# A change to a kernel

A Trainium2 kernel in Tile. Each change is traced through the code before it is run; then its result is given, and at the end why.

## The inputs

From the reference program:

~~~python
D_MODEL = 1024
BATCH = 1
SEQ = 128
DEPTH = 2
DEC_BATCH = 1
DEC_SEQ = 1024
PAST_LEN = 128
GRID_W = 64
HEAD_DIM = 64
ROPE_BASE = 10000.0
N_EVEN = (DEPTH + 1) // 2
N_ODD = DEPTH // 2
MIX_WIDTH = D_MODEL
A_HEADS = D_MODEL // 128
A_KV_HEADS = A_HEADS // 4
A_GROUP = A_HEADS // A_KV_HEADS
A_WIDTH = A_HEADS * HEAD_DIM
A_KV_WIDTH = A_KV_HEADS * HEAD_DIM
WINDOW = 128
BLOCK = 128
B_HEADS = D_MODEL // 128
B_WIDTH = B_HEADS * HEAD_DIM
DECAY_LORA = 64
AAA_LORA = 64
B_SHIFT_WIDTH = 3 * B_WIDTH + DECAY_LORA + AAA_LORA
C_HEADS = D_MODEL // 128
C_QK_DIM = 64
C_V_DIM = 2 * C_QK_DIM
C_WIDTH = C_HEADS * C_V_DIM
EVEN_IN = A_WIDTH + 2 * A_KV_WIDTH + A_WIDTH + B_SHIFT_WIDTH + B_WIDTH
ODD_IN = 2 * (C_HEADS * 2 * C_QK_DIM) + C_WIDTH + C_WIDTH
NORM_EPS = 1e-6
RWKV_LN_EPS = 64e-5
SUBLN_EPS = 1e-5
NEG_INF = -1e30
kernel_name = "hybrid_diffusion_prefix_step"
F32 = jnp.float32
~~~

The reference program's inputs, by name, type and shape:

~~~text
x_prompt: float32 [1, 128, 1024]
x_sample: float32 [1, 1024, 1024]
cache_a_k: float32 [1, 1, 128, 2, 64]
cache_a_v: float32 [1, 1, 128, 2, 64]
state_rwkv: float32 [1, 1, 2, 8, 64, 64]
cache_c_k: float32 [1, 1, 128, 8, 128]
cache_c_v: float32 [1, 1, 128, 8, 128]
c: float32 [1, 1024]
c_ctx: float32 [1024]
ada_w: float32 [2, 1024, 3072]
ada_b: float32 [2, 3072]
norm_pre: float32 [2, 1024]
norm_post: float32 [2, 1024]
w_out: float32 [2, 1024, 1024]
even_w_in: float32 [1, 1024, 3456]
a_sink: float32 [1, 8]
b_mu: float32 [1, 1664]
b_w0: float32 [1, 2, 512]
b_w2: float32 [1, 2, 64, 512]
b_a0: float32 [1, 2, 512]
b_a2: float32 [1, 2, 64, 512]
b_kk: float32 [1, 512]
b_ka: float32 [1, 512]
b_rk: float32 [1, 512]
b_ln_w: float32 [1, 512]
b_ln_b: float32 [1, 512]
odd_w_in: float32 [1, 1024, 4096]
c_lq1: float32 [1, 64]
c_lk1: float32 [1, 64]
c_lq2: float32 [1, 64]
c_lk2: float32 [1, 64]
c_subln: float32 [1, 128]
~~~

## The kernel

This version passes the check below. Parts that the changes do not touch are left out, as marked.

~~~python
import math
from contextlib import ExitStack
import numpy as np
import concourse.bass as bass
import concourse.tile as tile
from concourse import mybir
from concourse._compat import with_exitstack
F32 = mybir.dt.float32
F32R = mybir.dt.float32r
I32 = mybir.dt.int32
AF = mybir.ActivationFunctionType
ALU = mybir.AluOpType
AX = mybir.AxisListType
PSUM = bass.MemoryType.PSUM
DRAM = bass.MemoryType.DRAM
P = 128
D = 1024
KT = D // P
NT = 9
TOK = NT * P
THIRD = 384
# ... lines 22 to 33 left out
def rope_tables():
# ... lines 35 to 37 left out
    row = (t // 64).astype(np.float32)[:, None] * inv[None]
# ... lines 39 to 71 left out
def layout(a):
# ... lines 73 to 115 left out
    g["lora"] = w2.transpose(0, 2, 1, 3).reshape(P, 2, 512)
    return {n: np.ascontiguousarray(v) for n, v in g.items()}
# ... lines 118 to 120 left out
def hybrid_step(ctx: ExitStack, tc: tile.TileContext, I, O, stop=99):
    nc = tc.nc
    PE, VE, AE, GE, SP = nc.tensor, nc.vector, nc.scalar, nc.gpsimd, nc.sync
    def behind(ins, others):
        for o in others:
            if o is not None:
                tc.add_manual_dep(ins.ins, o.ins.name, mybir.DependencyInfo(
                    mybir.DependencyClass.NoSync, mybir.DependencyReason.DATA), reason="order")
    def space(name, bufs, **kw):
        return tc.tile_pool(name=name, bufs=bufs, reuse_waits="tile", **kw)
    uid = [0]
    def tl(pool, shape, tag, dt=F32, bufs=None):
        uid[0] += 1
        kw = {} if bufs is None else {"bufs": bufs}
        return pool.tile(list(shape), dt, tag=tag, name=f"{tag}_{uid[0]}", **kw)
    cp = ctx.enter_context(space("cp", 1))
    dp = ctx.enter_context(tc.tile_pool(name="dp", bufs=1, space=DRAM))
    prm = tl(cp, [P, NPRM], "prm")
    cst = tl(cp, [P, NKEEP], "cst")
    SP.dma_start(prm, I["prm"])
    SP.dma_start(cst, I["cst"][:, :NKEEP])
# ... lines 142 to 148 left out
    def load_cst(pool, *names):
        a, b = CST[names[0]][0], sum(CST[names[-1]])
        c = tl(pool, [P, b - a], f"cst{names[0]}", bufs=1)
        SP.dma_start(c, I["cst"][:, a:b])
        return [c[:, CST[n][0] - a:sum(CST[n]) - a] for n in names]
    rope_view = lambda c: c.rearrange("p (s t d) -> p s t d", s=2, t=8)
    def zipped(a, na, b, nb):
        x = y = 0
        while a is not None or b is not None:
            if b is None or (a is not None and x * nb <= y * na):
                x += 1
                if next(a, 0) == 0:
                    a = None
                    continue
            else:
                y += 1
                if next(b, 0) == 0:
                    b = None
                    continue
            yield
    def after(*works):
# ... lines 170 to 175 stand in the diff
    def some(work, n):
        for _ in range(n):
            if work is not None and next(work, 0) == 0:
                return
            yield
    def silu2(pool, x, out, tag="sge"):
        e = tl(pool, [P, x.shape[1]], tag, bufs=2)
        AE.activation(e, x, AF.Tanh, scale=0.5)
        VE.scalar_tensor_tensor(out, e, 1.0, x, op0=ALU.add, op1=ALU.mult)
    def rsqrt(pool, v):
        n = v.shape[1]
        y, t = tl(pool, [P, n], f"rsy{n}", bufs=2), tl(pool, [P, n], f"rst{n}", bufs=2)
        VE.tensor_scalar(t.bitcast(I32), v.bitcast(I32), 1, None, op0=ALU.logical_shift_right)
        VE.tensor_scalar(y.bitcast(I32), t.bitcast(I32), -1, 0x5F3759DF, op0=ALU.mult, op1=ALU.add)
        for _ in range(3):
            VE.tensor_tensor(t, y, y, ALU.mult)
            VE.scalar_tensor_tensor(t, t, -0.5, v, op0=ALU.mult, op1=ALU.mult)
            VE.scalar_tensor_tensor(y, t, 1.5, y, op0=ALU.add, op1=ALU.mult)
        return y
    def load_split(src, hi, lo, n, raw_pool, step=1024):
        for j in range(0, n, step):
# ... lines 197 to 199 left out
            AE.copy(hi[:, j:j + w], raw[:, :w])
            GE.tensor_tensor(lo[:, j:j + w], raw[:, :w], hi[:, j:j + w].bitcast(F32), ALU.subtract)
    sc = tl(cp, [P, 16], "sc")
    cin = pc("c", 0, 16)
    silu2(cp, cin, sc)
    VE.tensor_scalar(sc, sc, 0.5, None, op0=ALU.mult)
    gs = [tl(cp, [P, KT, 2], f"gs{l}") for l in range(2)]
    sh = [tl(cp, [P, KT, 2], f"sh{l}") for l in range(2)]
    gate = [tl(dp, [2, D], f"gate{l}") for l in range(2)]
    for l in range(2):
# ... lines 210 to 222 stand in the diff
            ps = tl(psum, [P, 512], tag)[:, 0:2]
            PE.transpose(ps, row, ident[:2, :2])
            m, j = (c + i) // 8, (c + i) % 8
            b = pc("adab", 24 * l + c + i)
            if m == 0:
                VE.tensor_scalar(sh[l][:, j], ps, b, None, op0=ALU.add)
            elif m == 1:
                VE.tensor_scalar(gs[l][:, j], ps, b, pc("npre", 8 * l + j), op0=ALU.add, op1=ALU.mult)
            else:
                VE.tensor_scalar(gcol[:, l, :, j], ps, b, pc("npost", 8 * l + j), op0=ALU.add, op1=ALU.mult)
            yield
    def mod_gate(l, psum, tag, rows):
        pt = tl(psum, [P, 512], tag)
        PE.transpose(pt[:16, :P], gcol[:, l].rearrange("p r c -> p (r c)"), ident)
        row = rows()[:16, :P]
        VE.tensor_copy(row, pt[:16, :P])
        SP.dma_start(gate[l].rearrange("r (c n) -> (r c) n", n=P), row)
    def sumsq(junk, x, out):
        AE.activation(junk, x, AF.Square, accum_out=out)
    def prenorm_third(l, i, xs, pool, psum, hh, hl):
        ss = tl(pool, [P, 3], "ss")
        for j, x in enumerate(xs):
            sumsq(tl(pool, [P, D], "junk"), x, ss[:, j:j + 1])
        VE.tensor_scalar(ss, ss, 1.0 / D, EPS, op0=ALU.mult, op1=ALU.add)
        rs = rsqrt(pool, ss)
        xn = []
        for j, x in enumerate(xs):
            n = tl(pool, [P, D], "xn", bufs=4)
            VE.tensor_scalar(n, x, rs[:, j:j + 1], None, op0=ALU.mult)
            xn.append(n)
        s = slice(THIRD * i, THIRD * i + THIRD)
        for k in range(KT):
# ... lines 255 to 262 left out
            VE.tensor_tensor(hl[:, k, s], hf, hh[:, k, s].bitcast(F32), ALU.subtract)
    def proj_steps(ps, hh, hl, wh, wl, t, n):
        s = slice(P * t, P * t + P)
        for k in range(KT):
            PE.matmul(ps[:, :n], hh[:, k, s], wh[:, k], start=k == 0, stop=False)
            PE.matmul(ps[:, :n], hh[:, k, s], wl[:, k], start=False, stop=False)
            PE.matmul(ps[:, :n], hl[:, k, s], wh[:, k], start=False, stop=k == KT - 1)
            yield
    def proj_nat(*args):
        for _ in proj_steps(*args):
            pass
    def proj_T(psum, hh, hl, wh, wl, tag="ps"):
        for i in range(3):
            ps = tl(psum, [P, 512], tag)
            s = slice(THIRD * i, THIRD * i + THIRD)
            for k in range(KT):
                PE.matmul(ps[:, :THIRD], wh[:, k], hh[:, k, s], start=k == 0, stop=False)
                PE.matmul(ps[:, :THIRD], wh[:, k], hl[:, k, s], start=False, stop=False)
                PE.matmul(ps[:, :THIRD], wl[:, k], hh[:, k, s], start=False, stop=k == KT - 1)
            yield i, ps
    def weights(pool, src, n, tag, raw_pool, step=1024, bufs=None):
        hi, lo = (tl(pool, [P, KT, n], tag + e, F32R, bufs) for e in "hl")
        load_split(src.rearrange("p k n -> p (k n)"), hi.rearrange("p k n -> p (k n)"),
                   lo.rearrange("p k n -> p (k n)"), KT * n, raw_pool, step)
        return hi, lo
    def rope_apply(pool, rope, ps, n, t, outs):
# ... lines 289 to 292 left out
        if t is None:
            for i, out in enumerate(outs):
                AE.copy(out, twice(ps, i))
# ... lines 296 to 305 left out
                             ALU.mult)
        for i, out in enumerate(outs):
            GE.tensor_tensor(out, twice(a, i), twice(b, i), ALU.add)
    yT0 = tl(dp, [D, TOK], "yT0")
    yT1 = tl(dp, [D, TOK], "yT1")
# ... lines 311 to 316 stand in the diff
    VE.tensor_scalar(nsink, sink, -1.0, None, op0=ALU.mult)
    def dup(ap):
        return ap.rearrange("p (o d) -> p o d", o=1).to_broadcast([ap.shape[0], 2, ap.shape[1]])
    def stack_split(dst, src):
        AE.copy(dst, src)
        VE.tensor_tensor(dst[64:], src[64:], dst[64:].bitcast(F32), ALU.subtract)
    def dup_split(hi, lo, src):
        h2, l2 = (v.rearrange("p (o d) -> p o d", o=2) for v in (hi, lo))
        AE.copy(h2, dup(src))
        VE.tensor_tensor(l2, dup(src), h2.bitcast(F32), ALU.subtract)
    def gate_T(pool, psum, hh, hl, wh, wl, out):
# ... lines 328 to 333 stand in the diff
        GE.memset(pad[:, P + 1:P + 3], 0.0)
        for j, ps in proj_T(psum, hh, hl, *w):
            a = P if j == 0 else 0
            if a:
                AE.copy(pad[:, 1:P + 1], ps[:, :P])
            AE.copy(pad[:, THIRD * j + a + 3:THIRD * j + THIRD + 3], ps[:, a:THIRD])
            yield
        n = TOK + 2
        s, m = tl(pool, [P, n], "bs", bufs=1), tl(pool, [P, n], "bm", bufs=1)
        GE.tensor_tensor(s, pad[:, 0:n], pad[:, 2:n + 2], ALU.add)
        AE.activation(m, pad[:, 1:n + 1], AF.Copy, scale=mu2[:, 0, i:i + 1])
        VE.scalar_tensor_tensor(m, s, mu2[:, 1, i:i + 1], m, op0=ALU.mult, op1=ALU.add)
# ... lines 346 to 351 stand in the diff
        AE.activation(s, m, AF.Square, scale=pc("kk", i - 4))
        at = lambda t: slice(P * t + 2 * (t > 0), P * t + 2 * (t > 0) + P)
        yb = tl(pool, [P, 2 * NT, 64], "yb", bufs=1)
        def norms():
            pss = tl(p_tr, [P, 512], "pt")
            for t in range(NT):
                PE.matmul(pss[:, 2 * t:2 * t + 2], s[:, at(t)], ind, start=True, stop=True)
# ... lines 359 to 362 left out
            AE.copy(yb, y.rearrange("p (n o) -> p n o", o=1).to_broadcast([P, 2 * NT, 64]))
# ... lines 364 to 367 left out
        def scale3(t0):
# ... lines 369 to 372 left out
            for lo, hi in ((0, 1), (1, 3)) if t0 == 0 else ((0, 3),):
                c = slice(at(t0 + lo).start, at(t0 + hi - 1).stop)
                VE.scalar_tensor_tensor(m[:, c], m[:, c], pc("kk", i - 4), pt[:, P * lo:P * hi], op0=ALU.mult,
                                        op1=ALU.mult)
        later += [None, norms, scale]
    def transposed(blocks, wp, rp, pool, psum, p_tr, hh, hl, ind):
# ... lines 379 to 385 stand in the diff
                work = b_block(i, now, later, pool, psum, p_tr, hh, hl, ind)
            else:
                o = tl(pool, [P, TOK + 4], "bo")[:, :TOK]
                work = gate_T(pool, psum, hh, hl, *now, o)
            for _ in work:
                yield
                f = later.pop(0) if later else None
                if f:
                    f()
            if kind != "b":
                SP.dma_start(gaT[P * i:P * i + P] if kind == "a" else pbT[P * (13 + i):P * (14 + i)], o)
        for f in later:
# ... lines 398 to 400 left out
    def a_group(g, hh, hl, wp, rp, ap, psum, rope, idb, msk):
        p_pr, p_tr, p_s, p_o = psum
        wh, wl = weights(wp, I["wa"][g], THIRD, "wa", rp, bufs=1)
        kst = tl(ap, [P, TOK], "kst", F32R)
        vh, vl = tl(ap, [P, NT, P], "vh", F32R), tl(ap, [P, NT, P], "vl", F32R)
        kr, vr = tl(ap, [P, P], "kr"), tl(ap, [P, 64], "vr")
        SP.dma_start(kr, I["akT"][g])
        SP.dma_start(vr, I["av"][:, g])
        stack_split(kst[:, 0:P], kr)
# ... lines 410 to 425 left out
        def turn(t):
# ... lines 427 to 429 left out
            stack_split(kp if t == 0 else kst[:, P * t:P * t + P], pk[:, :P])
# ... lines 431 to 433 left out
            AE.copy(qs[:, 0], pq)
            VE.tensor_tensor(qs[:, 1], pq, qs[:, 0].bitcast(F32), ALU.subtract)
        def near(t):
            if t == 0:
                return [(0, kp)], [(vph, vpl)], []
            lo, hi = max(1, t - 1), min(8, t + 1)
            kv = [(vh[:, j], vl[:, j]) for j in [0] + list(range(lo, hi + 1))]
            return ([(0, kst[:, 0:P]), (P, kst[:, P * lo:P * hi + P])], kv,
                    ([(P, 0)] if t > 1 else []) + ([(P * len(kv) - P, 1)] if t < 8 else []))
        def probs(t, hp):
# ... lines 444 to 466 left out
            VE.tensor_tensor(li, li, sm, ALU.add)
# ... lines 468 to 470 left out
        def values(t):
            kv = near(t)[1]
            pr = [prs.pop((t, hp)) for hp in range(2)]
            po = tl(p_o, [P, 512], "po")
            gt = tl(ap, [P, 2, P], "gt", bufs=2)
            tk = slice(P * t, P * t + P)
            SP.dma_start(gt, gaT[256 * g:256 * g + 256, tk].rearrange("(i p) n -> p i n", p=P))
            def parts(j):
                pt = tl(p_tr, [P, 512], "pt")
                for r in range(4):
                    PE.transpose(pt[:, P * r:P * r + P], pr[r // 2][:, r % 2, P * j:P * j + P], ident)
                ph, pl = tl(ap, [P, 512], "ph", F32R, bufs=2), tl(ap, [P, 512], "pl", F32R, bufs=2)
                AE.copy(ph, pt)
                VE.tensor_tensor(pl, pt, ph.bitcast(F32), ALU.subtract)
                return ph, pl
            nxt = parts(0)
            for j, (a, b) in enumerate(kv):
                ph, pl = nxt
                if j + 1 < len(kv):
                    nxt = parts(j + 1)
# ... lines 491 to 496 left out
            for e in range(2):
                s = slice(64 * e, 64 * e + 64)
# ... lines 499 to 515 left out
    VE.tensor_scalar(mu2[:, 0], pc("mu", 0, 13), -1.0, 1.0, op0=ALU.mult, op1=ALU.add)
    VE.tensor_scalar(mu2[:, 1], pc("mu", 0, 13), 0.5, None, op0=ALU.mult)
    with ExitStack() as ph1:
        hp = ph1.enter_context(space("hT0", 1))
        hh, hl = tl(hp, [P, KT, TOK], "hh", F32R), tl(hp, [P, KT, TOK], "hl", F32R)
        with ExitStack() as su:
# ... lines 522 to 528 stand in the diff
                for t in range(3 * i, 3 * i + 3):
                    x = tl(xp, [P, D], "x", bufs=4)
                    SP.dma_start(x, I["x"][P * t:P * t + P])
                    xs.append(x)
                prenorm_third(0, i, xs, xp, ps, hh, hl)
# ... lines 534 to 537 left out
        psum = [ph1.enter_context(space(n, b, space=PSUM))
                for n, b in (("ppr", 2), ("ptr", 3), ("psc", 1), ("ppo", 1))]
        left, right, rope = load_cst(bp, "left", "right", "rope")
        ind, = load_cst(rp, "ones")
        ind = ind[:, 0:P:64]
# ... lines 543 to 546 left out
        for i, n in enumerate((left, right)):
# ... lines 548 to 553 left out
        rest = transposed(blocks, wp, rp, bp, psum[0], psum[1], hh, hl, ind)
        run(some(rest, 7), 1, None, 1)
        run(rest, 56, mixer_a(), 2 * (4 * NT + 2 * NT - 2))
    if stop <= 1:
        SP.dma_start(O["d0"][:512], yT0[:512])
        SP.dma_start(O["d1"], pbT)
        return
    class Out:
        def __init__(s, l):
            s.l, s.pools, s.w = l, ExitStack(), []
            s.raw = s.pools.enter_context(space(f"or{l}", 2, side="right")) if l == 0 else None
        def load(s, n):
            k0 = len(s.w)
            p = s.pools.enter_context(space(f"ow{s.l}{k0}", 1, side="right"))
            for k in range(k0, k0 + n):
                hi, lo = tl(p, [P, D], f"wo{k}h", F32R), tl(p, [P, D], f"wo{k}l", F32R)
                load_split(I["wo"][s.l][:, k], hi, lo, D, s.raw)
                s.w.append((hi, lo))
            if k0 + n == KT:
                s.load_gate([tl(p, [P, D], f"gpb{r}") for r in range(2)])
        def load_gate(s, rows):
            s.gate = rows
            for r in range(2):
                SP.dma_start(rows[r], gate[s.l][r:r + 1].to_broadcast([P, D]))
    def out_tile(out, t, yT, res, pool, banks):
        yh, yl = tl(pool, [P, KT, P], "yh", F32R), tl(pool, [P, KT, P], "yl", F32R)
        y, x = tl(pool, [P, KT, P], "yt", bufs=2 - out.l), tl(pool, [P, D], "xr", bufs=1)
        SP.dma_start(y, yT[:, P * t:P * t + P].rearrange("(k p) n -> p k n", p=P))
        SP.dma_start(x, res)
        AE.copy(yh, y)
        VE.tensor_tensor(yl, y, yh.bitcast(F32), ALU.subtract)
# ... lines 585 to 587 left out
        for j in range(2):
            w = slice(512 * j, 512 * j + 512)
            for k, (wh, wl) in enumerate(out.w):
                PE.matmul(pss[j], yh[:, k], wh[:, w], start=k == 0, stop=False)
                PE.matmul(pss[j], yh[:, k], wl[:, w], start=False, stop=False)
                PE.matmul(pss[j], yl[:, k], wh[:, w], start=False, stop=k == KT - 1)
# ... lines 594 to 598 left out
        VE.tensor_tensor(v, ss[:, 0:1], ss[:, 1:2], ALU.add)
        VE.tensor_scalar(v, v, 1.0 / D, EPS, op0=ALU.mult, op1=ALU.add)
        rs = rsqrt(pool, v)
        for j in range(2):
            c = slice(512 * j, 512 * j + 512)
            VE.scalar_tensor_tensor(o[:, c], pss[j], rs[:, 0:1], out.gate[0 if t == 0 else 1][:, c], op0=ALU.mult,
                                    op1=ALU.mult)
# ... lines 606 to 612 stand in the diff
    VE.tensor_scalar(kac[:, 0], pc("ka", 0, 4), 0.5, None, op0=ALU.mult)
    VE.tensor_scalar(kac[:, 1], pc("ka", 0, 4), -0.5, 1.0, op0=ALU.mult, op1=ALU.add)
    rkh = tl(cp, [P, 4], "rkh")
    VE.tensor_scalar(rkh, pc("rk", 0, 4), 0.5, None, op0=ALU.mult)
    class Item:
        def __init__(s, pairs, start, first=True, last=True):
            s.pairs, s.start, s.first, s.last = pairs, start, first, last
            s.nl = len(pairs)
            s.steps = 8 // s.nl
        def lanes(s, d):
            w = 512 // s.nl
            for i, p in enumerate(s.pairs):
                yield p, slice(w * i, w * i + w), slice(s.start[d], s.start[d] + w)
        def chunks(s, x, d, scan=False):
# ... lines 627 to 629 left out
            return v[:, ::-1, ::-1, ::-1] if s.nl == 1 else v[:, :, ::-1, ::-1]
        def tile_at(s, x, d):
            return 3 - x if d and s.nl == 1 else x
    half_of = lambda j: slice(64 * j, 64 * j + 64)
    low, high = (lambda j: slice(64 * j, 64 * j + 32)), (lambda j: slice(64 * j + 32, 64 * j + 64))
    four = lambda x: x.rearrange("p (x a t) -> p x a t", a=2, t=64)
# ... lines 636 to 642 stand in the diff
            x = hb(pool, [P, 512])
            for p, c, tok in it.lanes(d):
                SP.dma_start(x[:, c], pbT[P * blk(p):P * blk(p) + P, tok])
# ... lines 646 to 656 stand in the diff
            else:
                for i, p in enumerate(it.pairs):
                    AE.activation(four(out)[:, i], order(ps)[:, i], AF.Tanh, scale=0.5,
# ... lines 660 to 666 stand in the diff
        EI = hb(pool, [P, 8, 65])
        VE.memset(EI[:, :, 0:1], 1.0)
        AE.activation(EI[:, :, 1:65], G.rearrange("p (n t) -> p n t", t=64), AF.Exp, scale=-C1)
        AE.activation(G, G, AF.Exp, scale=C1)
        AE.copy(it.D[:, d], EI[:, :, 64])
# ... lines 672 to 676 left out
        kbt = tl(pre, [P, 4, 4, 64], "kbt", bufs=2)
        bt, kt = kbt[:, :, 1:3], kbt[:, :, 0:4:3]
        VE.scalar_tensor_tensor(bt, four(ta), 1.0, order(nkk), op0=ALU.add, op1=ALU.mult)
        VE.tensor_tensor(bt, bt, four(G), ALU.mult)
        yield
        for i, p in enumerate(it.pairs):
            c = slice(512 // it.nl * i, 512 // it.nl * (i + 1))
            AE.activation(ta[:, c], ta[:, c], AF.Identity, scale=kac[:, 0, p:p + 1], bias=kac[:, 1, p:p + 1])
        ke = hb(pool, [P, 512])
        VE.tensor_tensor(four(ke), order(k), four(ta), ALU.mult)
        yield
        VE.tensor_tensor(kt, four(ke), four(G), ALU.mult)
        if d:
            vs = hb(pool, [P, 512])
            AE.copy(four(vs), order(v))
            v = vs
        it.front[d] = r, v, ke, kbt
        yield
    def b_front(it, d, pool, pre, ps_y, ps_a, vmask):
        r, v, ke, kbt = it.front[d]
        if d == 0:
            it.q, it.kb = {}, {}
# ... lines 699 to 722 stand in the diff
                pn = tl(ps_y, [P, 4, P], "py")
                for i, src in enumerate((kbt[:, x, 0:2].rearrange("p a t -> p (a t)"),
                                         kbt[:, x, 2:4].rearrange("p a t -> p (a t)"), v[:, P * x:P * x + P],
                                         zr[:, x, 0].rearrange("p a t -> p (a t)"))):
                    PE.transpose(pn[:, i], src, ident)
                AE.copy(it.kb[d][:, 2 * x:2 * x + 2], pn[:, 0:2])
                AE.copy(it.VU[:, x, d], pn[:, 2:3].to_broadcast([P, 2, P]))
                AE.copy(it.zn[:, d, x], pn[:, 3])
                yield
            pa = tl(ps_a, [P, 2, 2, 2, 2, 64], "pa")
            for x in (x0, x0 + 1):
                for a in range(2):
                    for h in range(2):
                        s = half_of(h)
# ... lines 737 to 744 left out
            it.tail = VE.tensor_tensor(it.q[d][:, 2 * x0:2 * x0 + 4].rearrange("p c h t -> p h c t"),
                             pa.rearrange("p h x a z t -> p h (x a) z t")[:, :, :, 1], mk(1, 4), ALU.mult)
            yield
            pv = tl(ps_y, [P, 2, 2, 64], "py")
            for x in (x0, x0 + 1):
                for h in range(2):
                    for a in range(2):
                        PE.matmul(pv[half_of(1 - a), x - x0, h], it.za[half_of(a), a, d, x, h],
                                  it.VU[half_of(a), x, d, a, half_of(h)], start=True, stop=True)
            AE.copy(it.av[:, d, x0:x0 + 2], pv.rearrange("p x h v -> p x (h v)"))
# ... lines 755 to 757 left out
    def b_subst(it, pre, eye):
        mp, rpb = tl(pre, [P, 32, 32], "mp"), tl(pre, [P, 16, 32], "rp")
        tmp = tl(pre, [P, 136], "tmp")
        za = units(it)
        SP.dma_start(rpb.rearrange("p t i -> p (t i)"), eye)
        for g in range(4):
            s = slice(32 * g, 32 * g + 32)
# ... lines 765 to 767 left out
        yield
        for j in range(31, 0, -1):
            t = j // 2
            n = 16 - t
            tv = tmp[:, :n * j].rearrange("p (t i) -> p t i", i=j)
# ... lines 773 to 780 stand in the diff
        for g in (0, 2, 1, 3):
# ... lines 782 to 788 stand in the diff
        yield
        pv = tl(ps_s, [P, 16, 32], "sc")
        for u in range(16):
            for e in range(2):
                PE.matmul(pv[high(e), u], za[1 - e][low(e), u, 32:64], rt11[low(e), u], start=True, stop=True)
        for e in range(2):
            AE.copy(v1[high(e)], pv[high(e)])
        yield
        pv = tl(ps_s, [P, 16, 32], "sc")
        for u in range(16):
            for e in range(2):
                PE.matmul(pv[low(e), u], v1[high(e), u], Rt[high(e), u, 32:64], start=True, stop=True)
        for e in range(2):
            AE.copy(Rt[low(e), :, 32:64], pv[low(e)])
        yield
        De = tl(pre, [P, 2, 8], "De")
# ... lines 805 to 818 stand in the diff
                             pe[:, e].rearrange("p d x t -> p (d x) t"),
                             De[:, :, 1 - e:8:2].rearrange("p d (x o) -> p (d x) o", o=1).to_broadcast([P, 8, 64]),
                             ALU.mult)
        yield
        for d in range(2):
            pt = tl(ps_s, [P, 4, 2, 64], "sc")
            for x in range(4):
                for h in range(2):
                    for e in range(2):
                        PE.matmul(pt[half_of(e), x, h], Rt[half_of(e), 8 * d + 2 * x + h],
                                  it.av[half_of(e), d, x, half_of(h)], start=True, stop=True)
            for e in range(2):
                AE.copy(it.VU[half_of(e), :, d, 1 - e], pt[half_of(e)].rearrange("p x h v -> p x (h v)"))
            yield
    def b_scan(it, lanes, H0, ring, ps_s, ps_y):
        S = {l: H0 for l in lanes}
        G = dict(S)
        for i in range(it.steps):
            for l in lanes:
                x, a = (l, i) if it.nl > 1 else (i // 2, i % 2)
                c, e = 2 * x + a, half_of(1 - a)
                ps = tl(ps_s, [P, 2, 2, P], "sc")
                pu, ph = ps[:, 0], ps[:, 1]
                if G[l] is not None:
                    for d in range(2):
                        PE.matmul(pu[e, d], it.E[:, d, c], G[l][:, d], start=True, stop=True)
                    VE.tensor_tensor(it.VU[e, x, :, a], it.VU[e, x, :, a], pu[e], ALU.add)
                yp = tl(ps_y, [P, 2, 64], "py")
                for d in range(2):
                    PE.matmul(ph[:, d], it.kb[d][:, c], it.VU[:, x, d, a], start=True, stop=True)
                Gn, Sn = ring("G"), ring("S")
                for h in range(2):
                    s = half_of(h)
                    if S[l] is None:
                        VE.tensor_copy(Gn[s, :, s], ph[s, :, s])
                    else:
                        it.tail = VE.tensor_tensor(Gn[s, :, s], S[l][s, :, s], ph[s, :, s], ALU.add)
                for d in range(2):
                    AE.activation(Sn[:, d], Gn[:, d], AF.Copy, scale=it.D[:, d, c:c + 1])
                for d in range(2):
                    rev = (lambda v: v[..., ::-1]) if d else (lambda v: v)
                    if S[l] is not None:
                        PE.matmul(yp[:, d], S[l][:, d], rev(it.zr[d][:, x, 1, 1 - a]), start=True, stop=False)
                    for h in range(2):
                        PE.matmul(yp[half_of(h), d], it.VU[:, x, d, a, half_of(h)], rev(it.q[d][:, c, h]),
                                  start=S[l] is None, stop=True)
                for d in range(2):
                    o = part_of(it, d).start + P * it.tile_at(x, d) + 64 * (1 - a if d else a)
                    yv = it.y[:, o:o + 64]
                    if o in it.done:
                        VE.tensor_tensor(yv, yv, yp[:, d], ALU.add)
                    else:
                        AE.copy(yv, yp[:, d])
                        it.done.add(o)
                S[l], G[l] = Sn, Gn
                yield
        it.state = S
    def b_finish(it, pool, ps_s, ones, cen, ind):
        for q in range(1 if it.nl > 1 else 2):
            part = slice(512 * q, 512 * q + 512)
# ... lines 879 to 889 stand in the diff
            yield
            pss = tl(ps_s, [P, 512], "sc")
            for t in range(4):
                PE.matmul(pss[:, 2 * t:2 * t + 2], sq[:, P * t:P * t + P], ind, start=True, stop=True)
            w = tl(pool, [P, 8], "csv", bufs=2)
            VE.tensor_scalar(w, pss[:, :8], 1.0 / 64, RWKV_EPS, op0=ALU.mult, op1=ALU.add)
            rs = rsqrt(pool, w)
            yield
            yb = sq
            AE.copy(yb.rearrange("p (n t) -> p n t", t=64),
# ... lines 900 to 906 stand in the diff
            for j in range(4):
                PE.transpose(pt[:, P * j:P * j + P], yb[:, P * j:P * j + P], ident)
            for p, c, tok in lanes:
                VE.scalar_tensor_tensor(yc[:, c], yc[:, c], pc("lnw", p), pt[:, c], op0=ALU.mult, op1=ALU.mult)
                VE.scalar_tensor_tensor(yc[:, c], yc[:, c], pc("lnb", p), v[:, c], op0=ALU.add, op1=ALU.add)
            VE.scalar_tensor_tensor(yc, yc, 0.5, gb, op0=ALU.mult, op1=ALU.mult)
            for p, c, tok in lanes:
                SP.dma_start(yT0[P * (4 + p):P * (5 + p), tok], yc[:, c])
            yield
    with ExitStack() as ph2:
        bc = ph2.enter_context(space("bc", 1))
        pool = ph2.enter_context(space("bpool", 1))
        early = ph2.enter_context(ExitStack())
        pre = early.enter_context(space("bpre", 1, side="right"))
        ps_a = ph2.enter_context(space("bpa", 2, space=PSUM))
        ps_y = ph2.enter_context(space("bpy", 2, space=PSUM))
        ps_s = ph2.enter_context(space("bps", 2, space=PSUM))
        hb = lambda pl, shape: tl(pl, shape, "hb", bufs=NHB)
        ones, cen, ma = load_cst(bc, "ones", "cen", "ma")
        eye = I["cst"][:, CST["eye"][0]:sum(CST["eye"])]
        ind = ones[:, 0:P:64]
        Rt = tl(pre, [P, 16, 64], "Rt")
        GE.memset(Rt, 0.0)
        states = {"G": [tl(bc, [P, 2, P], f"G{i}") for i in range(3)], "S": [tl(bc, [P, 2, P], f"S{i}") for i in range(3)]}
# ... lines 931 to 933 left out
        turn = {"G": 0, "S": 0}
        def ring(n):
            turn[n] += 1
            return states[n][turn[n] % 3]
# ... lines 938 to 948 stand in the diff
            b = Item([p], (P + 512, P), first=False)
            b.prev = a
# ... lines 951 to 957 stand in the diff
                H0 = ring("S")
                for h in range(2):
                    SP.dma_start(H0[half_of(h), :, half_of(h)], I["st"][it.pairs[0]][half_of(h)])
            else:
                H0 = it.prev.state[0]
            if it.nl == 1:
                yield from b_scan(it, [0], H0, ring, ps_s, ps_y)
                return
            for lanes in ([0, 1], [2, 3]):
                yield from b_scan(it, lanes, None, ring, ps_s, ps_y)
                for l in lanes:
# ... lines 969 to 975 stand in the diff
            return b_subst(items[i], pre, eye) if i < len(items) else None
# ... lines 977 to 988 stand in the diff
                    yield from mod_chunks(l, c, 1, pre, ps_y, "py", rows)
                mod_gate(l, ps_y, "py", rows)
        mod = mods()
        one = lambda work, n: run(work, 12, some(mod, n), n)
        one(prep(0, 0), 8)
        one(front(0, 0), 2)
        one(prep(0, 1), 8)
        one(front(0, 1), 2)
        sub = subst(0)
        one(prep(1, 0), 8)
# ... lines 999 to 1021 stand in the diff
    with space("lam2", 1) as lq:
        lamr = tl(lq, [P, 4, 64], "lamr")
        SP.dma_start(lamr.rearrange("p a b -> p (a b)"), I["lam"].rearrange("o a b -> o (a b)").to_broadcast([P, 256]))
        lamp, lame = tl(lq, [P, 2, 64], "lamp"), tl(lq, [P, 2], "lame")
        VE.tensor_tensor(lamp, lamr[:, 0:4:2], lamr[:, 1:4:2], ALU.mult)
        VE.reduce_sum(lame, lamp, axis=AX.X)
        AE.activation(lame, lame, AF.Exp)
        VE.tensor_tensor(nlam, lame[:, 1:2], lame[:, 0:1], ALU.subtract)
    VE.tensor_scalar(nlam, nlam, -LAM_INIT, None, op0=ALU.add)
    subl = tl(lp, [P, 1], "subl")
    VE.tensor_scalar(subl, pc("subln"), 0.5 * (1.0 - LAM_INIT), None, op0=ALU.mult)
    one = tl(lp, [P, 2], "one")
    VE.memset(one, 1.0)
    def split(hi, lo, src):
        AE.copy(hi, src)
        VE.tensor_tensor(lo, src, hi.bitcast(F32), ALU.subtract)
# ... lines 1038 to 1040 left out
    def c_project(h, hd, hh, hl, wp, rp, ap, psum, rope):
        p_pr, p_tr, p_s, p_o = psum
        wh, wl = weights(wp, I["wc"][h], THIRD, "wc", rp, 512)
        hd.kst = tl(ap, [P, 2, TOK], "kst", F32R)
# ... lines 1045 to 1050 left out
        SP.dma_start(kr, I["ckT"][h])
        SP.dma_start(vr, I["cv"][:, h])
        stack_split(hd.kst[:, :, 0:P], kr)
# ... lines 1054 to 1056 left out
        for t in range(NT):
            ps = tl(p_pr, [P, 512], "ps")
            for i, _ in enumerate(proj_steps(ps, hh, hl, wh, wl, t, THIRD)):
# ... lines 1060 to 1074 left out
            def keys(t=t, k=k):
# ... lines 1076 to 1078 left out
                stack_split(hd.kp if t == 0 else hd.kst[:, :, P * t:P * t + P], pt)
            yield
        for _ in range(KDEL):
# ... lines 1082 to 1125 left out
        VE.reduce_sum(li, sums, axis=AX.X)
# ... lines 1127 to 1129 left out
        VE.scalar_tensor_tensor(p[0], p[1], r, p[0], op0=ALU.mult, op1=ALU.add)
# ... lines 1131 to 1166 left out
        ps = tl(psum[0], [P, 512], "ps")[:, :THIRD]
# ... lines 1168 to 1175 left out
        AE.activation(g, ps, AF.Tanh, scale=0.5)
        VE.scalar_tensor_tensor(g, g, 1.0, ps, op0=ALU.add, op1=ALU.mult)
        yield
    def c_norm(h, i, hd, ap, psum):
# ... lines 1180 to 1182 left out
        sq = tl(ap, [P, THIRD], "sq", bufs=1)
# ... lines 1184 to 1191 left out
        VE.tensor_scalar(v, v, SUB_EPS, None, op0=ALU.add)
# ... lines 1193 to 1205 left out
        pr = tl(p_tr, [P, 3, P], "pt")
# ... lines 1207 to 1210 left out
        VE.scalar_tensor_tensor(g, o, subl, g, op0=ALU.mult, op1=ALU.mult)
# ... lines 1212 to 1214 left out
    C_GROUPS = [(0,)] + [(t, t + 1) for t in range(1, NT, 2)]
    def c_group(h, g, heads, ap, psum):
# ... lines 1217 to 1219 left out
        last = g + 1 == len(C_GROUPS)
# ... lines 1221 to 1223 left out
    with ExitStack() as ph3:
        hp = ph3.enter_context(space("hT1", 1))
        hh, hl = tl(hp, [P, KT, TOK], "hh", F32R), tl(hp, [P, KT, TOK], "hl", F32R)
        with ExitStack() as su:
            xp = su.enter_context(space("su1", 2))
# ... lines 1229 to 1259 left out
            todo = []
# ... lines 1261 to 1271 left out
        psum = [ph3.enter_context(space(n, b, space=PSUM))
                for n, b in (("cpr", 2), ("ctr", 2), ("csc", 1), ("cpo", 1))]
# ... lines 1274 to 1318 left out
        def last(ts):
# ... lines 1320 to 1333 left out
def kernel(**inputs):
# ... lines 1335 to 1338 left out
    I = {n: nc.dram_tensor(f"in_{n}_dram", a.shape, mybir.dt.from_np(a.dtype), kind="ExternalInput").ap()
# ... lines 1340 to 1348 left out
~~~

## The check

Each version is built for the chip and then run in the instruction-level simulator with its race detector on. The run must end, and the outputs must be finite and agree with the reference within bounds. A version can fail by a data race, a semaphore race, a deadlock, NaN or inf, wrong values, a read of memory that it has not written, or a refusal by the build. The simulator fills memory that was never written with NaN and refuses most reads of bytes that still belong to an earlier tile. Tile gives a tile its slot at its first write; tiles of one tag take their slots in the order in which the code first writes them, while other ready work may be reordered; a deadlock over slots is found when the kernel is built.

## Change 1, to the kernel above

~~~diff
--- before.py
+++ after.py
@@ -170,6 +170,14 @@
         for w in works:
             if w is not None:
                 yield from w
+    def timeline(*parts):
+        todo = [(a, i) for i, (w, n, a, b) in enumerate(parts) if w is not None]
+        while todo:
+            t, i = min(todo)
+            todo.remove((t, i))
+            w, n, a, b = parts[i]
+            if next(w, 0) != 0:
+                todo.append((t + (b - a) / n, i))
     def run(*works):
         for _ in zipped(*works):
             pass
@@ -210,13 +218,15 @@
         b = pc("adab", 24 * l + 8, 8)
         VE.tensor_scalar(b, b, 1.0, None, op0=ALU.add)
     gcol = tl(cp, [P, 2, 2, 8], "gcol")
-    def mod_chunks(l, c, n, pool, psum, tag, rows):
-        w = tl(pool, [P, KT, P * n], "adaw", bufs=2)
-        SP.dma_start(w, I["ada_w"][l][:, P * c:P * c + P * n].rearrange("(k p) n -> p k n", p=P))
+    def mod_chunks(l, c, n, pool, psum, tag, rows, bufs=2):
+        w = []
+        for k in range(0, KT, 4):
+            w.append(tl(pool, [P, 4, P * n], "adaw", bufs=bufs))
+            SP.dma_start(w[-1], I["ada_w"][l][P * k:P * k + 512, P * c:P * c + P * n].rearrange("(k p) n -> p k n", p=P))
         for i in range(n):
             pr = tl(psum, [P, 512], tag)[0:2, 0:P]
             for k in range(KT):
-                PE.matmul(pr, sc[:, 2 * k:2 * k + 2], w[:, k, P * i:P * i + P], start=k == 0, stop=k == KT - 1)
+                PE.matmul(pr, sc[:, 2 * k:2 * k + 2], w[k // 4][:, k % 4, P * i:P * i + P], start=k == 0, stop=k == KT - 1)
             row = rows()[:2, :P]
             AE.copy(row, pr)
             yield
@@ -311,6 +321,8 @@
     x1d = tl(dp, [TOK, D], "x1d")
     pbT = tl(dp, [21 * P, TOK], "pbT")
     gaT = tl(dp, [512, TOK], "gaT")
+    lowT = tl(dp, [P, 2, TOK], "lowT", F32R)
+    loraT = tl(dp, [P, 2, 2, 2, 512], "loraT", F32R)
     sink = tl(cp, [P, 8], "sink")
     SP.dma_start(sink, I["sink"].to_broadcast([P, 8]))
     nsink = tl(cp, [P, 8], "nsink")
@@ -328,6 +340,26 @@
         for i, ps in proj_T(psum, hh, hl, wh, wl):
             silu2(pool, ps[:, :THIRD], out[:, THIRD * i:THIRD * i + THIRD])
             yield
+    def low_rank(m, z, pool):
+        if z == 0:
+            AE.activation(m[:64], m[:64], AF.Tanh)
+        for c, t in ((slice(0, P), slice(0, P)), (slice(P + 2, TOK + 2), slice(P, TOK))):
+            SP.dma_start(pbT[P * 12 + 64 * z:P * 12 + 64 * z + 64, t], m[64 * z:64 * z + 64, c])
+        x = tl(pool, [P, TOK + 4], "bo")[:, :TOK]
+        for e in range(2):
+            SP.dma_start(x[64 * e:64 * e + 64], pbT[P * 12 + 64 * z:P * 12 + 64 * z + 64])
+        o = tl(pool, [P, TOK + 2], "bs", F32R, bufs=1)[:, :TOK]
+        stack_split(o, x)
+        SP.dma_start(lowT[:, z], o)
+    def lora_split(z, pool):
+        x = tl(pool, [P, TOK + 4], "bo")[:, :1024]
+        for e in range(2):
+            SP.dma_start(x[64 * e:64 * e + 64], I["lora"][64 * z:64 * z + 64].rearrange("p a n -> p (a n)"))
+        hi, lo = (tl(pool, [P, TOK + 2], n, F32R, bufs=1)[:, :1024] for n in ("bs", "bm"))
+        AE.copy(hi, x)
+        VE.tensor_tensor(lo, x, hi.bitcast(F32), ALU.subtract)
+        for i, v in enumerate((hi, lo)):
+            SP.dma_start(loraT[:, z, i].rearrange("p a n -> p (a n)"), v)
     def b_block(i, w, later, pool, psum, p_tr, hh, hl, ind):
         pad = tl(pool, [P, TOK + 4], "bo")
         GE.memset(pad[:, 0:TOK + 4:TOK + 3], 0.0)
@@ -346,6 +378,9 @@
         def store(x, blk):
             SP.dma_start(pbT[P * blk:P * blk + P, 0:P], x[:, 0:P])
             SP.dma_start(pbT[P * blk:P * blk + P, P:TOK], x[:, P + 2:TOK + 2])
+        if i == 12:
+            later += [lambda z=z: low_rank(m, z, pool) for z in range(2)]
+            return
         store(m, i)
         if not 4 <= i < 8:
             return
@@ -379,7 +414,7 @@
         src = {"a": I["wga"], "b": I["wpb"], "g": I["wgb"]}
         load = lambda b: weights(wp, src[b[0]][b[1]], P, "wg", rp)
         w = load(blocks[0])
-        later = []
+        later = [lambda z=z: lora_split(z, pool) for z in range(2)]
         for n, (kind, i) in enumerate(blocks):
             now, w = w, load(blocks[n + 1]) if n + 1 < len(blocks) else None
             if kind == "b":
@@ -522,7 +557,7 @@
             xp = su.enter_context(space("su", 2))
             ps = su.enter_context(space("psu", 4, space=PSUM))
             for j in range(4):
-                for _ in mod_chunks(0, 4 * j, 4, xp, ps, "ps", lambda: tl(xp, [P, P], "mrow")):
+                for _ in mod_chunks(0, 4 * j, 4, xp, ps, "ps", lambda: tl(xp, [P, P], "mrow"), 4):
                     pass
             for i in range(3):
                 xs = []
@@ -606,7 +641,7 @@
             GE.tensor_tensor(o[:, c], o[:, c], x[:, c], ALU.add)
         return o
     C1 = 0.5 * math.exp(-0.5)
-    NHB = 12
+    NHB = 11
     half = tl(cp, [P, 16], "half")
     VE.tensor_scalar(half, pc("w0", 0, 16), 0.5, None, op0=ALU.mult)
     kac = tl(cp, [P, 2, 4], "kac")
@@ -636,7 +671,7 @@
     def part_of(it, d):
         a = 0 if it.nl > 1 else it.start[d] - P
         return slice(a, a + 512)
-    def b_prep(it, d, wal, lora, pool, pre, ps_y, rmask):
+    def b_prep(it, d, pool, pre, ps_y, rmask):
         if d == 0:
             it.zr, it.front, it.D = {}, {}, tl(pool, [P, 2, 8], "D", bufs=3)
         def load(blk):
@@ -646,11 +681,19 @@
             return x
         k, nkk, r, v = load(lambda p: 4 + p), load(lambda p: 17 + p), load(lambda p: p), load(lambda p: 8 + p)
         order = lambda x: it.chunks(x, d)
-        def low_rank(row, w0, out):
+        low = tl(pool, [P, 2, 512], "low", F32R)
+        for p, c, tok in list(it.lanes(d))[:1]:
+            SP.dma_start(low[:, :, :512 // it.nl], lowT[:, :, tok])
+        lora = []
+        for p in it.pairs:
+            lora.append(tl(pool, [P, 4, P], "lora", F32R, bufs=2))
+            SP.dma_start(lora[-1], loraT[:, :, :, d, P * p:P * p + P].rearrange("p z e n -> p (z e) n"))
+        def low_rank(z, w0, out):
             ps = tl(ps_y, [P, 512], "py")
-            for p, c, tok in it.lanes(d):
-                PE.matmul(ps[:, c], lora[row:row + 64, d, P * p:P * p + P], wal[row:row + 64, tok], start=True,
-                          stop=True)
+            w = 512 // it.nl
+            for i in range(it.nl):
+                for e in range(2):
+                    PE.matmul(ps[:, w * i:w * i + w], lora[i][:, 2 * z + e], low[:, z, :w], start=e == 0, stop=e == 1)
             if it.nl == 1:
                 w = w0 + it.pairs[0]
                 AE.activation(four(out), order(ps), AF.Tanh, scale=0.5, bias=half[:, w:w + 1])
@@ -660,7 +703,7 @@
                                   bias=half[:, w0 + p:w0 + p + 1])
         G, ta = hb(pool, [P, 512]), hb(pool, [P, 512])
         low_rank(0, 4 * d, G)
-        low_rank(64, 8 + 4 * d, ta)
+        low_rank(1, 8 + 4 * d, ta)
         VE.tensor_scalar(G, G, 1.0, None, op0=ALU.add)
         VE.tensor_tensor_scan(G, rmask, G, 0.0, op0=ALU.mult, op1=ALU.add)
         yield
@@ -699,24 +742,17 @@
             it.VU = tl(pool, [P, 4, 2, 2, P], "VU", bufs=3)
             it.zn, it.av = tl(pre, [P, 2, 4, P], "zn", bufs=2), tl(pre, [P, 2, 4, P], "av", bufs=2)
             it.za = tl(pre, [P, 2, 2, 4, 2, 64], "za", bufs=2)
-            if it.first:
-                it.kbs, it.seen = tl(pool, [P, 512 if it.nl > 1 else 1024], "kbs", bufs=2), set()
-            else:
-                it.kbs, it.seen = it.prev.kbs, it.prev.seen
-        it.q[d] = tl(pool, [P, 8, 2, 64], f"q{d}", bufs=3 - d)
-        it.kb[d] = tl(pool, [P, 8, P], f"kb{d}", bufs=3 - d)
+            it.kbs = tl(dp, [2, P, 512 if it.nl > 1 else 1024], "kbs", bufs=2) if it.first else it.prev.kbs
+        it.q[d] = tl(pool, [P, 8, 2, 64], f"q{d}", bufs=3)
+        it.kb[d] = tl(pool, [P, 8, P], f"kb{d}", bufs=3)
         order = lambda x: it.chunks(x, d)
         zr = it.zr[d]
-        part = part_of(it, d)
-        fresh = part.start not in it.seen
-        it.seen.add(part.start)
-        kd = it.kbs[:, part] if fresh else hb(pool, [P, 512])
+        kd = hb(pool, [P, 512])
         for i, p in enumerate(it.pairs):
             w = slice(None) if it.nl == 1 else slice(i, i + 1)
             VE.scalar_tensor_tensor(order(kd)[:, w], four(ke)[:, w], rkh[:, p:p + 1], order(r)[:, w], op0=ALU.mult,
                                     op1=ALU.mult)
-        if not fresh:
-            VE.tensor_tensor(it.kbs[:, part], it.kbs[:, part], kd, ALU.add)
+        SP.dma_start(it.kbs[d][:, part_of(it, d)], kd)
         yield
         for x0 in (0, 2):
             for x in (x0, x0 + 1):
@@ -773,8 +809,6 @@
             GE.tensor_tensor(tv, mp[:, j:j + 1, 0:j].to_broadcast([P, n, j]),
                              rpb[:, t:16, j:j + 1].to_broadcast([P, n, j]), ALU.mult)
             GE.tensor_tensor(rpb[:, t:16, 0:j], rpb[:, t:16, 0:j], tv, ALU.add)
-            if j % 3 == 0:
-                yield
         it.rpb = rpb
     def b_invert(it, Rt, pool, pre, ps_s, ps_a):
         rpb, za = it.rpb, units(it)
@@ -782,7 +816,9 @@
             s = slice(32 * g, 32 * g + 32)
             o = 32 * (g % 2)
             behind(VE.transpose(Rt[s, :, o:o + 32].rearrange("p u (c o) -> p c o u", o=2),
-                                rpb[s].rearrange("p c i -> p (c i)")), it.wait)
+                                rpb[s].rearrange("p c i -> p (c i)")),
+                   [getattr(n, "tail", None) for n in it.near])
+        it.free = True
         rt11, v1 = hb(pool, [P, 16, 32]), hb(pool, [P, 16, 32])
         for e in range(2):
             VE.transpose(rt11[low(e)], Rt[low(e), :, 0:32])
@@ -805,14 +841,13 @@
         VE.memset(De, -0.5)
         w = 1 if it.nl == 1 else 2
         VE.tensor_scalar(De[:, :, 1:8:w], it.D[:, :, 0:7:w], -0.5, None, op0=ALU.mult)
-        it.E = tl(pool, [P, 2, 8, 64], "E")
+        it.E = tl(pool, [P, 2, 8, 64], "E", bufs=2)
         pe = tl(ps_a, [P, 2, 2, 4, 64], "pa")
         for d in range(2):
             for x in range(4):
-                for h in range(2):
-                    for e in range(2):
-                        PE.matmul(pe[half_of(h), e, d, x], it.zn[half_of(e), d, x, half_of(h)],
-                                  Rt[half_of(e), 8 * d + 2 * x + h], start=True, stop=True)
+                for h, e in ((0, 0), (1, 1), (0, 1), (1, 0)):
+                    PE.matmul(pe[half_of(h), e, d, x], it.zn[half_of(e), d, x, half_of(h)],
+                              Rt[half_of(e), 8 * d + 2 * x + h], start=True, stop=True)
             yield
         for e in range(2):
             VE.tensor_tensor(it.E[:, :, 1 - e:8:2].rearrange("p d x t -> p (d x) t"),
@@ -879,11 +914,14 @@
             lanes = [(p, c, slice(t.start - it.start[0] + (512 * q + P if it.nl == 1 else 0),
                                   t.stop - it.start[0] + (512 * q + P if it.nl == 1 else 0)))
                      for p, c, t in it.lanes(0)]
-            yc, sq, gb, v = (hb(pool, [P, 512]) for _ in range(4))
+            yc, sq, v, kd, gb = (hb(pool, [P, 512]) for _ in range(5))
+            SP.dma_start(kd, it.kbs[0][:, part])
+            SP.dma_start(gb, it.kbs[1][:, part])
             ps = tl(ps_s, [P, 512], "sc")
             PE.matmul(ps, cen, it.y[:, part], start=True, stop=True)
             AE.activation(sq, ps, AF.Square)
             AE.copy(yc, ps)
+            VE.tensor_tensor(kd, kd, gb, ALU.add)
             for p, c, tok in lanes:
                 SP.dma_start(gb[:, c], pbT[P * (13 + p):P * (13 + p) + P, tok])
                 SP.dma_start(v[:, c], pbT[P * (8 + p):P * (8 + p) + P, tok])
@@ -900,7 +938,7 @@
                     rs.rearrange("p (n o) -> p n o", o=1).to_broadcast([P, 8, 64]))
             yield
             pb = tl(ps_s, [P, 512], "sc")
-            PE.matmul(pb, ones, it.kbs[:, part], start=True, stop=True)
+            PE.matmul(pb, ones, kd, start=True, stop=True)
             VE.tensor_tensor(v, pb, v, ALU.mult)
             yield
             pt = tl(ps_s, [P, 512], "sc")
@@ -938,11 +976,6 @@
         rmask = tl(bc, [P, 512], "rmask")
         GE.memset(rmask, 1.0)
         GE.memset(rmask[:, 0:512:64], 0.0)
-        lora = tl(bc, [P, 2, 512], "lora")
-        SP.dma_start(lora, I["lora"])
-        wal = tl(bc, [P, TOK], "wal")
-        SP.dma_start(wal, pbT[P * 12:P * 13])
-        AE.activation(wal[0:64], wal[0:64], AF.Tanh)
         items = []
         for p in range(4):
             a = Item([p], (P, P + 512), last=False)
@@ -951,7 +984,7 @@
             items += [a, b]
         items.append(Item([0, 1, 2, 3], (0, 0)))
         def scan_all(it):
-            it.y = tl(pool, [P, 512 if it.nl > 1 else 1024], "y") if it.first else it.prev.y
+            it.y = tl(pool, [P, 512 if it.nl > 1 else 1024], "y", bufs=2) if it.first else it.prev.y
             if it.nl > 1:
                 H0 = None
             elif it.first:
@@ -969,7 +1002,7 @@
                     for h in range(2):
                         SP.dma_start(O["st"][it.pairs[l]][half_of(h)], it.state[l][half_of(h), :, half_of(h)])
         def prep(i, d):
-            return b_prep(items[i], d, wal, lora, pool, pre, ps_y, rmask) if i < len(items) else None
+            return b_prep(items[i], d, pool, pre, ps_y, rmask) if i < len(items) else None
         def front(i, d):
             return b_front(items[i], d, pool, pre, ps_y, ps_a, ma) if i < len(items) else None
         def subst(i):
@@ -977,12 +1010,13 @@
         def invert(i):
             if i >= len(items):
                 return None
-            items[i].wait = [getattr(items[j], "tail", None) for j in (i - 1, i + 1) if 0 <= j < len(items)]
+            items[i].near = [items[j] for j in (i - 1, i + 1) if 0 <= j < len(items)]
             return b_invert(items[i], Rt, pool, pre, ps_s, ps_a)
         for it in items:
             it.done = it.prev.done if not it.first else set()
         rows = lambda: tl(pre, [16, P], "mrow")
-        MAIN, SIDE = (27, 36), 40
+        TS, TI, TE = (0, 0.86), (0.3, 1), (0, 0.6)
+        TF0, TP1, TF1, TB, TP0, M = (0, 0.35), (0, 0.25), (0.35, 0.7), 0.72, (0.78, 1.1), 6
         def mods():
             for l, a in ((0, 16), (1, 0)):
                 for c in range(a, 24):
@@ -999,23 +1033,24 @@
         run(sub, 11, front(1, 0), 12)
         one(prep(1, 1), 8)
         run(invert(0), 8, front(1, 1), 12)
+        sub = subst(1)
         one(prep(2, 0), 8)
-        sub = subst(1)
-        next(sub)
+        run(sub, 1, None, 1)
+        done = None
         for i, it in enumerate(items):
             if i + 1 == len(items):
                 one(None, 99)
                 early.close()
                 w0 = Out(0)
                 w0.load(5)
-            finish = b_finish(it, pool, ps_s, ones, cen, ind) if it.last else None
-            run(after(zipped(scan_all(it), 8, sub, 11), zipped(invert(i + 1), 8, finish, 10)), MAIN[it.last],
-                zipped(after(zipped(front(i + 2, 0), 12, prep(i + 2, 1), 5),
-                             zipped(front(i + 2, 1), 12, prep(i + 3, 0), 5)), 34, some(mod, 6), 6), SIDE)
-            sub = subst(i + 2)
-            next(sub, None) if sub else None
+            timeline((scan_all(it), it.steps * it.nl, *TS), (invert(i + 1), 8, *TI), (done, 5 if it.nl > 1 else 10, *TE),
+                     (front(i + 2, 0), 12, *TF0), (prep(i + 2, 1), 5, *TP1), (front(i + 2, 1), 12, *TF1),
+                     (subst(i + 2), 2, TB, TB + 0.01), (prep(i + 3, 0), 5, *TP0), (some(mod, M), M, 0, 1))
+            done = b_finish(it, pool, ps_s, ones, cen, ind) if it.last else None
+        run(done, 1, None, 1)
     if stop <= 2:
         SP.dma_start(O["d0"], yT0)
+        w0.pools.close()
         return
     lp = ctx.enter_context(space("lam", 1))
     nlam = tl(lp, [P, 1], "nlam")
~~~

### Trace

1. Hunks in order.
   - `timeline`: host-side ordering of generators.
   - `mod_chunks`: tag "adaw" becomes two `[P, 4, P*n]` tiles per call; setup passes bufs 4.
   - New DRAM tiles `lowT` `[P,2,TOK]` and `loraT` `[P,2,2,2,512]`, both F32R.
   - New `low_rank` and `lora_split`, on tags "bo", "bs", "bm", with SP DMAs.
   - `b_block` 12 queues `low_rank` instead of storing; `later` starts with `lora_split`.
   - `NHB` goes from 12 to 11.
   - `b_prep`: F32R SBUF tiles "low" and "lora" (bufs 2), loaded by SP; matmuls at K=128.
   - `b_front`: `kbs` moves to DRAM, bufs 2; q1 and kb1 get 3 slots.
   - `b_subst` loses inner yields; `b_invert` takes tails late; `E` and `y` get 2 slots.
   - `b_finish`: five "hb" tiles, two reads of `kbs`, one add.
   - `lora`/`wal` removed from "bc"; a new main loop and an early-exit `pools.close()`.

2. `mod_chunks`: with n=4 a tile is 4·512·4 = 8 KiB per partition; four slots take 32 KiB, and the old two at 16 KiB also took 32 KiB. With n=1 it is 2 KiB twice, against 4 KiB twice. Matmul k=0 reads `w[0][:, 0]`, k=5 reads `w[1][:, 1]`, k=7 `w[1][:, 3]`. The source rows `P*k : P*k+512` for k=0 and 4 cover 1024. Both halves fit in two slots, so the values and slots agree.

3. `low_rank` values. `m` has TOK+2 columns; slices `0:P` and `P+2:TOK+2` go to `0:P` and `P:TOK`, 128 + 1024 = 1152. Rows 64z to 64z+63 are written to `pbT` and read back twice, into partitions 0–63 and 64–127. `pbT` is a Tile tile, so the read waits on those writes. `stack_split(o, x)` leaves hi above and lo below. `lora_split` makes hi and lo of duplicated weights. The product is (hi+lo) times [hi; lo], which is the wanted sum at K=128. The arithmetic is sound.

4. Can "bm" be overwritten before `low_rank` z=1 reads `m`? The slot is held until the last access, and two queue entries are popped at two of the next block's three projection yields, before a next b block writes "bs"/"bm". Older entries could sit ahead of them; the block order and `scale` are left out, so that part is not decided.

5. Are the new DMAs legal on their issuing engine? The lines are:
   `lowT = tl(dp, [P, 2, TOK], "lowT", F32R)` and `SP.dma_start(lowT[:, z], o)` with `o` F32R;
   `SP.dma_start(loraT[:, z, i]..., v)` with `v` F32R;
   `low = tl(pool, [P, 2, 512], "low", F32R)` and `SP.dma_start(low[...], lowT[:, :, tok])`;
   `lora.append(tl(pool, [P, 4, P], "lora", F32R, bufs=2))` and `SP.dma_start(lora[-1], loraT[...])`.
   Each destination has dtype float32r. Equal dtypes on both ends would suggest a plain copy. The Trainium skill's page "DMA: Bandwidth & Descriptors" says the reverse: a float32r source counts as float32, so a float32r destination is always a cast. It also says that casting in a DMA belongs to SWDGE, issued from GpSimd only, and that this split is enforced at build time. All four DMAs are on `nc.sync`, which is HWDGE.

6. Does some line escape this through a view? `lowT[:, z]`, `loraT[...]`, `low[...]` and `lora[-1]` carry no `.bitcast(F32)`; the rearranges keep the dtype. The printed passing code does not contradict it: `load_split` fills F32R through `AE.copy` from a raw tile, `kst` through `stack_split` from an F32 `kr`, and `load_cst`, `prm`, `kr`, `vr`, `x`, `y` are F32 destinations. No printed older DMA has a float32r destination. The first offender traced is the one in `lora_split(0)`, popped at the first yield of the first block of `transposed`, on every build. This is a refusal.

7. "lora" with two slots and four pairs in item 8: tiles 2 and 3 are first written before any matmul. Tile 2 needs tile 0 released, and tile 0's last read is in `low_rank(1, ...)`. Does that close a cycle? Those i=0 and i=1 matmuls need only `low`, lora 0 and 1, and the second "py" slot, which they take next in tag order. They are ready work and may go ahead of the blocked i=2 matmuls of `low_rank(0, ...)`; then both slots free. The scheduler can get through, though narrowly.

8. Indices: `loraT[:, :, :, d, cols]` has z step 2048 and e step 1024, so `(z e)` merges to four rows of step 1024, and `lora[i][:, 2*z+e]` selects them. With nl=1, `low` holds 512 columns; with nl=4 it holds 128 shared by all pairs, since all lanes use the same tokens.

9. `kbs` in DRAM: `front(i+2, 0)` of a third pair stores `kd` to it. Until that store ends `kd` is pinned in "hb". After `prep(i+2, 1)` its r, ke and reversed v remain, so with front's v that makes 5; the second half of `b_finish` wants 5 more, 10 of 11. `invert`'s `rt11` and `v1` release without `kd`, as does front's v. No cycle shows. In `b_finish`, `gb` is overwritten by the `pbT` load after `VE.tensor_tensor(kd, kd, gb, ALU.add)`, a write-after-read that Tile orders.

10. `b_invert` late tails: `getattr(n, "tail", None)` returns instructions already traced, so its edges point backwards only. Doubling `y` adds 4 KiB and doubling `E` adds another 4 KiB; the pool totals include left-out lines and cannot be formed.

11. Weighing: the arithmetic, reordering and slots hold where the printed lines show them. The SP DMAs into float32r tiles violate a rule that is enforced while building and are met on every schedule before any simulation. The forecast is that the build refuses the kernel at the first such `SP.dma_start`.

Verdict before the run: the build refuses it (chance of passing: 14 in 100).

### Result

The version was refused by the build.

~~~text
ValueError: only gpsimd can initiate dmas that cast (dtypes that differ, or float32r to float32r), but attempted to cast in_=AP(tensor=Tile(name='bs_179_722', shape=VecI64([128, 1154]), dtype=dt.float32r, base_partition=0, manual_sbuf_range=None, manual_base_name=None, donated_from=None), offset=0, ap=[[1154, 128], [1, 1024]], const_val=None, runtime_checks=(), dep_tracking_offset=None) to out=AP(tensor=Tile(name='loraT_18_84', shape=VecI64([128, 2, 2, 2, 512]), dtype=dt.float32r, base_partition=0, manual_sbuf_range=None, manual_base_name=None, donated_from=None), offset=0, ap=[[4096, 128], [1, 1024]], const_val=None, runtime_checks=(), dep_tracking_offset=None)
  line 186, in some: if work is not None and next(work, 0) == 0:
  line 429, in transposed: f()
  line 417, in <lambda>: later = [lambda z=z: lora_split(z, pool) for z in range(2)]
  line 362, in lora_split: SP.dma_start(loraT[:, z, i].rearrange("p a n -> p (a n)"), v)
~~~

## Trying a fix

Step 5 found it: bs_179_722, a [128, 1154] float32r tile sliced to 1024 columns, goes to float32r loraT_18_84 from SP. GpSimd may issue such casts, so that store and the three like it, the `lowT` store and the `low` and `lora` loads, move to `GE`.

~~~diff
--- before.py
+++ after.py
@@ -351,5 +351,5 @@
         o = tl(pool, [P, TOK + 2], "bs", F32R, bufs=1)[:, :TOK]
         stack_split(o, x)
-        SP.dma_start(lowT[:, z], o)
+        GE.dma_start(lowT[:, z], o)
     def lora_split(z, pool):
         x = tl(pool, [P, TOK + 4], "bo")[:, :1024]
@@ -360,5 +360,5 @@
         VE.tensor_tensor(lo, x, hi.bitcast(F32), ALU.subtract)
         for i, v in enumerate((hi, lo)):
-            SP.dma_start(loraT[:, z, i].rearrange("p a n -> p (a n)"), v)
+            GE.dma_start(loraT[:, z, i].rearrange("p a n -> p (a n)"), v)
     def b_block(i, w, later, pool, psum, p_tr, hh, hl, ind):
         pad = tl(pool, [P, TOK + 4], "bo")
@@ -684,9 +684,9 @@
         low = tl(pool, [P, 2, 512], "low", F32R)
         for p, c, tok in list(it.lanes(d))[:1]:
-            SP.dma_start(low[:, :, :512 // it.nl], lowT[:, :, tok])
+            GE.dma_start(low[:, :, :512 // it.nl], lowT[:, :, tok])
         lora = []
         for p in it.pairs:
             lora.append(tl(pool, [P, 4, P], "lora", F32R, bufs=2))
-            SP.dma_start(lora[-1], loraT[:, :, :, d, P * p:P * p + P].rearrange("p z e n -> p (z e) n"))
+            GE.dma_start(lora[-1], loraT[:, :, :, d, P * p:P * p + P].rearrange("p z e n -> p (z e) n"))
         def low_rank(z, w0, out):
             ps = tl(ps_y, [P, 512], "py")
~~~

All four float32r transfers now leave from the engine the message permits, with operands and float32r types unchanged, so the refusal should go. Tile still orders stores before loads. New risk is the Pool queue sharing these DMAs with the substitution's work. A second fault may have been hidden: the four `lora` tiles over two slots, the longer `hb` demand, or an SBUF total resting on left-out lines. Passing is somewhat more likely than not. Chance of passing: 62 in 100.

The patched version was refused by the build.

~~~text
ValueError: Not enough space for pool "bpre" with 55.09375 kb per partition, max_allocated=0 in MemoryType.SB. There was 53.65625 kb per partition left
  Pool allocated at kernel.py:958
  line 1378, in kernel: hybrid_step(tc, I, O)
~~~

### A second try, on top of the first

The first fault is gone: the refusal of casting DMAs no longer shows, and a space fault that it hid does. "bpre" wants 55.09375 KiB per partition where 53.65625 are left, 1.4375 too many. Its tags give that sum: za 16, kbt, zn and av 8 each, Rt, mp and adaw 4 each, rp 2, tmp 0.53125, mrow 0.5, De 0.0625. The change took 4 off adaw, but outside "bpre" it added 24 (low, lora, q1, kb1, E, y) against 18.53125 saved (kbs, one hb slot, the old lora and wal). A repair must free 1.4375. One adaw slot gives 2: with n = 1 the matmuls k = 0 to 3 finish with w[0] before k = 4 to 7 read w[1]. Fewer hb slots would risk its tight demand.

~~~diff
--- before.py
+++ after.py
@@ -1021,5 +1021,5 @@
             for l, a in ((0, 16), (1, 0)):
                 for c in range(a, 24):
-                    yield from mod_chunks(l, c, 1, pre, ps_y, "py", rows)
+                    yield from mod_chunks(l, c, 1, pre, ps_y, "py", rows, 1)
                 mod_gate(l, ps_y, "py", rows)
         mod = mods()
~~~

"bpre" falls to 53.09375 KiB under 53.65625, leaving 0.5625. The second half's load waits only for four matmuls that need the first half and one "py" slot, so a single adaw slot closes no cycle, and setup keeps its four. Open risks are slot order in the new main loop, above all hb with 11 slots and four `lora` tiles over two, and values of paths not yet run. Passing is more likely than not. Chance of passing: 66 in 100.

The patched version passed the check.

The run confirms both cures: the casts leave from GpSimd, and "bpre" fits with one "adaw" slot. It also shows that two `lora` slots and 11 `hb` slots build without a deadlock here; it was not run on a chip. The first patch did not pass alone, and the second was run only on top of it. Given up is the overlap of one half's "adaw" load with the matmuls on the other half; no further float32r DMA on SP is printed.

## Why change 1 failed

The rule that decides the first refusal is the build's: only gpsimd may start a DMA that casts, and float32r to float32r counts as one. Before the change the printed DMAs moved float32 data, and the engines made the float32r tiles.

The second refusal has another rule: a pool needs, per partition, the sum over its tags of slots times the largest tile, and that must fit in what the pools already open leave. By the second try's numbers the change put a net 5.46875 KiB outside "bpre" and took 4 off it, so the kernel before it had 0.03125 KiB to spare when "bpre" was placed.

On a chip. The build refuses this version, so no program exists and nothing reaches a chip.

The trace in hindsight. Step 5 decided the first refusal, and step 6 placed it in `lora_split(0)`. Step 11's "slots hold where the printed lines show them" did not reach space: step 10 counted `y` and `E` and stopped at "cannot be formed", yet "bpre" sums from printed lines and the net change outside it could be counted; the second refusal came from there, though the room left is known only from its message. Step 7's "The scheduler can get through, though narrowly" was borne out for the patched version, which keeps two `lora` slots, and so was step 9's "No cycle shows". Step 4 still rests on left-out lines, though the patched version passed with the reads of `m` unchanged.

To carry over. When a change adds a DMA on `nc.sync` or `nc.scalar` that touches a float32r tile, check the dtypes of both ends: dtypes that differ count as a cast, equal float32r ends still do too, and any DMA that casts belongs on GpSimd. When it also adds slots, sum what it adds and saves per partition, over every pool open together, since a first refusal can hide a lack of space.
